# A change to a kernel

A Trainium2 kernel in Tile for eight cores. Each change is traced through the code before it is run; then its result is given, and at the end why.

## The inputs

From the reference program:

~~~python
D_MODEL = 2048
BATCH = 1
SEQ = 512
DEPTH = 1
GRID_W = 64
CTX_LEN = 256
CHUNK = 128
ROWS_PER_CHUNK = CHUNK // GRID_W
MIX_W = D_MODEL
A_WIDTH = MIX_W // 2
A_HEADS = 8
A_HEAD_DIM = A_WIDTH // A_HEADS
B_WIDTH = MIX_W - A_WIDTH
B_HEADS = 4
B_DV = B_WIDTH // B_HEADS
B_DK = B_DV // 2
B_KEY_W = B_HEADS * B_DK
GATE_RANK = 16
GATE_TAU = 16.0
FFN_HIDDEN = -(-8 * D_MODEL // (3 * 256)) * 256
P_IN = 2 * A_WIDTH + 2 * B_KEY_W + 2 * B_WIDTH + 2 * GATE_RANK
EPS = 1e-6
kernel_name = 'hybrid_gmlp_gla_prefix_dit'
_drawn_inputs = setup_float32
def setup_float32(seed: int = 0) -> dict:
    key = jax.random.key(0)
    ks = iter(jax.random.split(key, 32))
    f32 = jnp.float32
    def nrm(shape, scale=1.0):
        return jax.random.normal(next(ks), shape, f32) * scale
    def gain(shape):
        return 1.0 + nrm(shape, 0.05)
    L = DEPTH
    return {
        'x': nrm((BATCH, SEQ, D_MODEL)),
        'c': nrm((BATCH, D_MODEL)),
        'ctx': nrm((BATCH, CTX_LEN, D_MODEL)),
        'c_ctx': nrm((D_MODEL,)),
        'w_mod': nrm((L, D_MODEL, 6 * D_MODEL), 0.5 * D_MODEL ** -0.5),
        'b_mod': nrm((L, 6 * D_MODEL), 0.01),
        'g_pre_mix': gain((L, D_MODEL)),
        'g_post_mix': gain((L, D_MODEL)),
        'g_pre_ffn': gain((L, D_MODEL)),
        'g_post_ffn': gain((L, D_MODEL)),
        'w_in': nrm((L, D_MODEL, P_IN), D_MODEL ** -0.5),
        'gmlp_ln_g': gain((L, A_WIDTH)),
        'gmlp_ln_b': nrm((L, A_WIDTH), 0.01),
        'gmlp_ws': nrm((L, A_HEADS, CHUNK, CHUNK), CHUNK ** -0.5),
        'gmlp_bs': gain((L, A_HEADS, CHUNK)),
        'gla_wd2_fwd': nrm((L, GATE_RANK, B_KEY_W), GATE_RANK ** -0.5),
        'gla_bd_fwd': nrm((L, B_KEY_W), 0.1),
        'gla_wd2_bwd': nrm((L, GATE_RANK, B_KEY_W), GATE_RANK ** -0.5),
        'gla_bd_bwd': nrm((L, B_KEY_W), 0.1),
        'gla_out_g': gain((L, B_WIDTH)),
        'w_out': nrm((L, MIX_W, D_MODEL), MIX_W ** -0.5),
        'w_ffn_in': nrm((L, D_MODEL, 2 * FFN_HIDDEN), D_MODEL ** -0.5),
        'w_ffn_out': nrm((L, FFN_HIDDEN, D_MODEL), FFN_HIDDEN ** -0.5),
    }
def setup_float32(seed=0):
    import zlib
    import numpy as np
    out = dict(_drawn_inputs(seed))
    spreads = {}
    factors = {'ctx': 2.773,
     'c_ctx': 4.233,
     'b_mod': 3.519,
     'g_post_mix': 3.499,
     'g_pre_ffn': 2.853,
     'g_post_ffn': 3.79,
     'gmlp_ln_g': 6.208,
     'gmlp_ln_b': 64.0,
     'gmlp_bs': 6.447,
     'gla_wd2_fwd': 3.473,
     'gla_bd_fwd': 8.0,
     'gla_wd2_bwd': 2.837,
     'gla_bd_bwd': 8.0,
     'gla_out_g': 6.951}
    for name, (base, spread) in spreads.items():
        noise = np.random.default_rng([zlib.crc32(name.encode()), seed]).standard_normal(out[name].shape)
        drawn = base * np.exp(spread * noise) if base else spread * noise
        out[name] = __import__('jax').numpy.asarray(drawn.astype(out[name].dtype))
    for name, factor in factors.items():
        out[name] = (out[name] * factor).astype(out[name].dtype)
    return out
def setup_inputs():
    return {k: jnp.asarray(v).astype(jnp.bfloat16) for k, v in setup_float32(0).items()}
~~~

## The kernel

This version passes the check below. Parts that the changes do not touch are left out, as marked.

~~~python
import contextlib
import numpy as np
import concourse.bass as bass
from concourse import mybir
BF = mybir.dt.bfloat16
F32 = mybir.dt.float32
AF = mybir.ActivationFunctionType
OP = mybir.AluOpType
ORDERED = {mybir.EngineType.Activation, mybir.EngineType.SP, mybir.EngineType.Pool, mybir.EngineType.PE}
RG = [list(range(8))]
D = 2048
KT = 16
EPS = 1e-6
CLAMP = 38.0
HID = 704
DBG = {}
def input_shard_spec():
    return {"w_ffn_out": (None, None, ("core_a", "core_b", "hbm"))}
def _decay_tables():
    t = np.arange(128)
    tabs = np.zeros((128, 2, 640), np.float32)
    for d in range(2):
        def span(lo, hi):
            return ((t >= lo) & (t < hi)).astype(np.float32)
        for i in range(128):
            if d == 0:
                a = span(i + 1, 64) if i < 64 else span(64, i + 1)
                s = (i // 64) * 64
                b = span(i + 1, s + 32) if i < s + 32 else span(s + 32, i + 1)
                iq, ik = span(0, i + 1), span(i + 1, 128)
                m = (i // 32) * 32 + 16
                dd = span(m, i + 1) if i >= m else -span(i + 1, m)
            else:
                a = span(64, i) if i >= 64 else span(i, 64)
                s = (i // 64) * 64
                b = span(s + 32, i) if i >= s + 32 else span(i, s + 32)
                iq, ik = span(i, 128), span(0, i)
                m = (i // 32) * 32 + 16
                dd = span(i, m) if i < m else -span(m, i)
            tabs[:, d, i] = a
            tabs[:, d, 128 + i] = b
# ... lines 42 to 45 left out
def _consts():
    ident = np.eye(128, dtype=np.float32)
    j = np.arange(128)[:, None]
    i = np.arange(128)[None, :]
    maskf = (j <= i).astype(np.float32)
    maskb = (j >= i).astype(np.float32)
# ... lines 52 to 59 left out
C_ID, C_REP, C_TAB = 0, 128, 256
C_TOT = C_TAB + 1280
C_MF = C_TOT + 2
C_W = C_MF + 256
class Mem:
    def __init__(self, pool):
        self.pool, self.n = pool, 0
    def at(self, off, shape, dt, name):
        return self.pool.tile(list(shape), dt, name=name, tag=name, offset=off)
def kernel(tc, ins, outs):
# ... lines 70 to 81 left out
    with tc.sbuf_pool(name="small", bufs=1) as sm, tc.sbuf_pool(name="big", bufs=1) as bigp, \
            tc.psum_pool(name="psum", bufs=8) as pp, contextlib.ExitStack() as order:
        order.enter_context(tc.manual_schedule(engines=ORDERED))
        def ps(shape, dt=F32):
            return pp.tile(list(shape), dt, name="ps", tag="ps")
        def t(shape, dt, name, bufs=None):
            if bufs:
                return sm.tile(list(shape), dt, name=name, tag=name, bufs=bufs)
            return sm.tile(list(shape), dt, name=name, tag=name)
        big = Mem(bigp)
        mm = nc.tensor.matmul
        R1 = 0
        R2 = R1 + 22528
        R3 = R2 + 22528
        R4 = R3 + 24576
        R5 = R4 + 32768
        R6 = R5 + 40960
        R7 = R6 + 16384
        wm2 = big.at(R4, [128, 3, KT, 256], BF, "wm2")
        xT = big.at(R3, [128, KT, 768], BF, "xT")
        win = big.at(R2, [128, KT, 544], BF, "win")
        wug = big.at(R7, [128, KT, 256], BF, "wug")
        wm1 = [[big.at(R5 + 8192 * kh + 4096 * m, [128, 8, 256], BF, "wm1%d%d" % (kh, m)) for m in range(2)] for kh in range(2)]
        PCS = ((0, 4), (4, 8), (8, 12), (12, 14), (14, 16))
        xg = [big.at(R5 + 16384 + 1536 * a, [128, 8, b - a, 96], BF, "xg%d" % q) for q, (a, b) in enumerate(PCS)]
        xown = big.at(R1, [96, D], BF, "xown")
        junk = big.at(R1 + 4096, [96, 1024], BF, "junk")
        junk2 = big.at(R1 + 6144, [96, 1024], BF, "junk2")
        azs = [big.at(R1 + 8192 + 2048 * i, [128, 512], F32, "az%d" % i) for i in range(3)]
        dT = big.at(R1 + 14336, [33, 768], BF, "dT")
        WA = [big.at(R1 + 6144 + 1024 * w, [128, KT, 32], BF, "WA%d" % w) for w in range(2)]
        xsb = [big.at(R1 + 15872 + 192 * a, [128, b - a, 96], BF, "xsb%d" % q) for q, (a, b) in enumerate(PCS)]
        cst = t([128, C_W], BF, "cst")
        rows = t([40, 128], BF, "rows")
        rowb = t([3, 256], BF, "rowb")
        ident = cst[:, C_ID:C_ID + 128]
        tabs = cst[:, C_TAB:C_TAB + 1280].rearrange("p (d m) -> p d m", d=2)
        wmod = ins["w_mod"]
        bmod = ins["b_mod"]
        xd, cd = ins["x"], ins["ctx"]
        wi = ins["w_in"]
        W_D, W_K, W_VV, W_V, W_Q = 0, 32, 160, 288, 416
        def ldw(dst0, n, src, parts=1):
            kn = KT // parts
            for p in range(parts):
                dma(out=win[:, kn * p:kn * p + kn, dst0:dst0 + n], in_=wi[0, 128 * kn * p:128 * kn * (p + 1), src].rearrange("(k p) c -> p k c", p=128))
        def ldm(kh, m):
            dma(out=wm1[kh][m][:], in_=wmod[0, 1024 * kh:1024 * kh + 1024, bass.ds(pid * 256 + 2048 * m, 256)].rearrange("(k p) c -> p k c", p=128))
        adma = nc.scalar.dma_start
        adma(out=win[:, :, W_D:W_D + 32], in_=wi[0, :, 5120:5152].rearrange("(k p) c -> p k c", p=128))
        adma(out=rows[0:16, :], in_=ins["c"][0, :].rearrange("(k p) -> k p", p=128))
        adma(out=rows[16:32, :], in_=ins["c_ctx"][:].rearrange("(k p) -> k p", p=128))
        adma(out=cst[:, 0:256], in_=ctab[:, 0:256])
        dma(out=xown[0:64, :], in_=xd[0, bass.ds(pid * 64, 64), :])
        dma(out=xown[64:96, :], in_=cd[0, bass.ds(pid * 32, 32), :])
        ldm(0, 0)
        ldm(0, 1)
        dma(out=rowb[0:2, :], in_=bmod[0, 0:4096].rearrange("(m c) -> m c", c=2048)[:, bass.ds(pid * 256, 256)])
        dma(out=rowb[2:3, :], in_=ins["g_pre_mix"][:, bass.ds(pid * 256, 256)])
        ldm(1, 0)
        wd2s = t([33, 256], BF, "wd2s")
        nc.vector.memset(wd2s[:], 0.0)
        hcol = bass.ds((pid // 2) * 128, 128)
        dma(out=wd2s[0:16, 0:128], in_=ins["gla_wd2_fwd"][0, :, hcol])
        dma(out=wd2s[16:32, 128:256], in_=ins["gla_wd2_bwd"][0, :, hcol])
        dma(out=wd2s[32:33, 0:128], in_=ins["gla_bd_fwd"][:, hcol])
        dma(out=wd2s[32:33, 128:256], in_=ins["gla_bd_bwd"][:, hcol])
        ldm(1, 1)
        def ldk(q, n):
            dma(out=win[:, 4 * q:4 * q + 4 * n, W_K:W_K + 128], in_=wi[0, 512 * q:512 * q + 512 * n, bass.ds((pid // 2) * 128 + 2560, 128)].rearrange("(k p) c -> p k c", p=128))
        ldk(0, 1)
        ws = t([128, 128], BF, "ws")
        lbrow = t([1, 128], BF, "lbrow")
        bs = t([1, 128], BF, "bs")
        psel = t([32, 4, 128], BF, "psel")
        rowb2 = t([9, 256], BF, "rowb2")
        xres = t([128, 4, 256], BF, "xres")
        wout = t([128, KT, 256], BF, "wout")
        modT = t([128, 8, 8], F32, "modT")
        mpar = t([128, 2, 256], F32, "mpar")
        ssall = t([32, 128], BF, "ssall")
        eps_t = t([128, 1], F32, "eps_t")
        nc.vector.memset(eps_t[:], EPS)
        half_t = t([128, 4], F32, "half_t")
        nc.vector.memset(half_t[:], -0.5)
        ones_t = t([128, 128], BF, "ones_t")
        nc.vector.memset(ones_t[:], 1.0)
        ones = ones_t[:]
        sel4 = t([128, 7], BF, "sel4")
        nc.vector.memset(sel4[:], 0.0)
        nc.vector.memset(sel4[:, 3:4], 1.0)
        def rsqrt(dst, src, n=1):
            nc.gpsimd.tensor_tensor(out=dst, in0=src, in1=half_t[0:src.shape[0], 0:n], op=OP.pow)
        c1 = tc.collective(replica_groups=RG, shared_outs=[modT[:], ssall[:], dT[0:32, :]] + [q[:] for q in xg], sems=8)
        cc = c1.__enter__()
        s_mod, s_ss = cc.sems[0:2]
        s_x = cc.sems[2:7]
        s_d = cc.sems[7]
        nc.vector.memset(dT[32:33, :], 1.0)
        lnexp = lambda: nc.scalar.preload_act_table_set("natural_log_exp_and_others")
        lnexp()
        ss = t([96, 2], F32, "ss")
        nc.scalar.activation(junk[:], xown[:, 0:1024], AF.Square, accum_out=ss[:, 0:1])
        nc.vector.tensor_tensor_reduce(out=junk2[:], in0=xown[:, 1024:2048], in1=xown[:, 1024:2048], scale=1.0, scalar=0.0, op0=OP.mult, op1=OP.add, accum_out=ss[:, 1:2])
        ms = t([96, 1], F32, "ms")
        nc.vector.tensor_tensor(out=ms[:], in0=ss[:, 0:1], in1=ss[:, 1:2], op=OP.add)
        rs = t([96, 1], F32, "rs")
        nc.scalar.activation(rs[:], ms[:], AF.Ln, scale=1.0 / D, bias=eps_t[0:96, :])
        nc.scalar.activation(rs[:], rs[:], AF.Exp, scale=-0.5)
        diag = t([96, 96], BF, "diag")
        nc.vector.tensor_scalar(out=diag[:], in0=ident[0:96, 0:96], scalar1=rs[:], scalar2=None, op0=OP.mult)
        qA = [big.at(R6 + 512 * d, [128, 4, 64], BF, "qA%d" % d) for d in range(2)]
        qB = [big.at(R6 + 1024 + 512 * d, [128, 4, 2, 32], BF, "qB%d" % d) for d in range(2)]
        kA = [big.at(R6 + 2048 + 1024 * d, [128, 4, 128], BF, "kA%d" % d) for d in range(2)]
        kB = [big.at(R6 + 4096 + 2048 * d, [128, 4, 2, 128], BF, "kB%d" % d) for d in range(2)]
        kD = [big.at(R6 + 8192 + 4096 * d, [128, 4, 4, 128], BF, "kD%d" % d) for d in range(2)]
        for d in range(2):
            for z in (kA, kB, kD):
                nc.gpsimd.memset(z[d][:], 0.0)
        pcr = ps([128, 32], BF)
        nc.tensor.transpose(pcr[:], rows[0:32, :], ident[0:32, 0:32])
# ... lines 203 to 205 left out
        pwm = ps([128, 256])
        def warm(n):
            for i in range(n):
                mm(pwm[:], lhsT=ident, rhs=cst[:, 0:256], start=True, stop=True)
# ... lines 210 to 215 left out
        nc.vector.tensor_copy(xsb[0][:], xch[0][:])
        nc.scalar.copy(xsb[1][:], xch[1][:])
        nc.vector.tensor_copy(xsb[2][:], xch[2][:])
        nc.scalar.copy(xsb[3][:], xch[3][:, 0:2, :])
        nc.scalar.copy(xsb[4][:], xch[3][:, 2:4, :])
        def modulate(k):
            R, h = k // 2, k % 2
            q = min(k // 4, 3) + (k >= 14)
            src = xg[q][:, :, k - PCS[q][0], :]
            for (c0, c1_, w, s0, s1) in ((0, 256, 1, 64, 96), (256, 768, 0, 0, 64)):
                dst = xT[:, k, c0:c1_].rearrange("p (r c) -> p r c", r=8)
                sc, sh = modT[:, R, 4 * h + w:4 * h + w + 1], modT[:, R, 4 * h + 2 + w:4 * h + 3 + w]
                if w == 0 or (k > 7 and k not in (8, 12, 14)) or k % 4 == 3:
                    nc.vector.tensor_scalar(out=dst, in0=src[:, :, s0:s1], scalar1=sc, scalar2=sh, op0=OP.mult, op1=OP.add)
                else:
                    nc.scalar.activation(dst, src[:, :, s0:s1], AF.Identity, scale=sc, bias=sh)
        def send_x(q):
            inc = cc.remote_dma_broadcast_einops(xg[q][:].rearrange("p r k c -> p r (k c)"), xsb[q][:].rearrange("p k c -> p (k c)"), remote_sem=s_x[q], repeat="R p f -> S p R f")
            cc.wait_inc(s_x[q], inc, acquire=[xg[q][:]])
        send_x(0)
        prb = ps([128, 2, 4], BF)
        for h in range(2):
            nc.tensor.transpose(prb[:, h, 0:3], rowb[:, 128 * h:128 * h + 128], ident[0:3, 0:3])
        colb = t([128, 2, 3], F32, "colb")
        nc.vector.tensor_copy(colb[:], prb[:, :, 0:3])
        NW = [[[0, 0], [0, 0]], [[0, 0], [5, 0]]]
        pm = [[ps([128, 2]) for h in range(2)] for m in range(2)]
        for kh in range(2):
            for m in (0, 1):
                for h in range(2):
                    warm(NW[kh][m][h])
                    for k in range(8):
                        mm(pm[m][h][:], lhsT=wm1[kh][m][:, k, 128 * h:128 * h + 128], rhs=cs[:, :, 8 * kh + k], start=(kh == 0 and k == 0), stop=(kh == 1 and k == 7))
        msend = t([128, 2, 2, 2], F32, "msend")
        b1 = t([128, 2], F32, "b1")
        nc.vector.tensor_scalar(out=b1[:], in0=colb[:, :, 1], scalar1=1.0, scalar2=None, op0=OP.add)
        for h in range(2):
            nc.vector.tensor_scalar(out=msend[:, h, 1, :], in0=pm[0][h][:], scalar1=colb[:, h, 0:1], scalar2=None, op0=OP.add)
            nc.vector.tensor_scalar(out=msend[:, h, 0, :], in0=pm[1][h][:], scalar1=b1[:, h:h + 1], scalar2=colb[:, h, 2:3], op0=OP.add, op1=OP.mult)
        inc = cc.remote_dma_broadcast_einops(modT[:], msend[:].rearrange("p h s c -> p (h s c)"), remote_sem=s_mod, repeat="R p f -> S p R f")
        cc.wait_inc(s_mod, inc, acquire=[modT[:]])
        send_x(1)
        nc.gpsimd.memset(win[0:1, 4, W_K:W_K + 1], 0.0)
        ldk(1, 1)
        mview = modT[:].rearrange("p R (h s w) -> p (R h) s w", h=2, s=2)
        wdw = win[:, :, W_D:W_D + 32]
        Sbf = t([128, KT, 2], BF, "Sbf")
        nc.vector.tensor_tensor(out=WA[0][:], in0=wdw, in1=mview[:, :, 0, 0].unsqueeze(2).to_broadcast([128, KT, 32]), op=OP.mult)
        nc.gpsimd.tensor_tensor(out=WA[1][:], in0=wdw, in1=mview[:, :, 0, 1].unsqueeze(2).to_broadcast([128, KT, 32]), op=OP.mult)
        nc.vector.tensor_copy(Sbf[:], mview[:, :, 1, :])
        modulate(0)
        pd = ps([32, 98])
        qof = [q for q, (a, b) in enumerate(PCS) for _ in range(a, b)]
        for k in range(KT):
            mm(pd[:, 96:98], lhsT=win[:, k, W_D:W_D + 32], rhs=Sbf[:, k, :], start=(k == 0), stop=(k == KT - 1))
        for (w, lo, hi) in ((0, 0, 64), (1, 64, 96)):
            for k in range(KT):
                mm(pd[:, lo:hi], lhsT=WA[w][:, k, :], rhs=xsb[qof[k]][:, k - PCS[qof[k]][0], lo:hi], start=(k == 0), stop=(k == KT - 1))
        dS = t([32, 2], F32, "dS")
        dsb = t([32, 96], BF, "dsb")
        nc.vector.tensor_copy(dS[:], pd[:, 96:98])
        nc.vector.tensor_scalar(out=dsb[:, 0:64], in0=pd[:, 0:64], scalar1=dS[:, 0:1], scalar2=None, op0=OP.add)
        nc.vector.tensor_scalar(out=dsb[:, 64:96], in0=pd[:, 64:96], scalar1=dS[:, 1:2], scalar2=None, op0=OP.add)
        inc = 0
        for (lo, hi, c0, c1_) in ((0, 64, 256, 768), (64, 96, 0, 256)):
            inc += cc.remote_dma_broadcast_einops(dT[0:32, c0:c1_].rearrange("p (r c) -> p r c", r=8), dsb[:, lo:hi], remote_sem=s_d, repeat="R p f -> S p R f")
        cc.wait_inc(s_d, inc, acquire=[dT[0:32, :]])
        send_x(2)
        nc.gpsimd.memset(win[0:1, 8, W_K:W_K + 1], 0.0)
        ldk(2, 1)
        ldk(3, 1)
        modulate(1)
        modulate(2)
        send_x(3)
        send_x(4)
        nc.gpsimd.memset(cst[0:1, 256:257], 0.0)
        dma(out=cst[:, 256:C_W], in_=ctab[:, 256:C_W])
        ldw(W_Q, 128, bass.ds((pid // 2) * 128 + 2048, 128))
        ldw(W_VV, 128, bass.ds(pid * 128 + 3072, 128))
        dma(out=ws[:], in_=ins["gmlp_ws"][0, bass.ds(pid, 1), :, :].rearrange("o i j -> (o i) j"))
        dma(out=lbrow[:], in_=ins["gmlp_ln_b"][:, bass.ds(pid * 128, 128)])
        dma(out=bs[:], in_=ins["gmlp_bs"][0, bass.ds(pid, 1), :])
        dma(out=psel[:], in_=pstab[bass.ds(pid, 1), :, :, :].rearrange("o a n b -> (o a) n b"))
        ldw(W_V, 128, bass.ds(pid * 128 + 1024, 128))
        dma(out=rowb2[0:4, :], in_=bmod[0, 4096:12288].rearrange("(m c) -> m c", c=2048)[:, bass.ds(pid * 256, 256)])
        for m, nm in enumerate(("g_post_mix", "g_pre_ffn", "g_post_ffn")):
            dma(out=rowb2[4 + m:5 + m, :], in_=ins[nm][:, bass.ds(pid * 256, 256)])
        dma(out=rowb2[7:8, 0:128], in_=ins["gla_out_g"][:, bass.ds(pid * 128, 128)])
        dma(out=rowb2[8:9, 0:128], in_=ins["gmlp_ln_g"][:, bass.ds(pid * 128, 128)])
        dma(out=wug[:, :, 0:128], in_=wi[0, :, bass.ds(pid * 128, 128)].rearrange("(k p) c -> p k c", p=128))
        dma(out=wug[:, :, 128:256], in_=wi[0, :, bass.ds(pid * 128 + 4096, 128)].rearrange("(k p) c -> p k c", p=128))
        dma(out=xres[:], in_=xd[0, :, bass.ds(pid * 256, 256)].rearrange("(t p) c -> p t c", p=128))
        def ldm2(m, k0, k1):
            dma(out=wm2[:, m, k0:k1, :], in_=wmod[0, 128 * k0:128 * k1, bass.ds(pid * 256 + 2048 * (m + 2), 256)].rearrange("(k p) c -> p k c", p=128))
        ldm2(0, 0, KT)
        ldm2(1, 0, KT)
        dma(out=wout[:], in_=ins["w_out"][0, :, bass.ds(pid * 256, 256)].rearrange("(k p) c -> p k c", p=128))
        GOFF = R5
        E1 = [big.at(GOFF + 4096 * d, [128, 4, 4, 128], BF, "E1%d" % d) for d in range(2)]
        EDq = [big.at(GOFF + 8192 + 1024 * d, [128, 4, 128], BF, "EDq%d" % d) for d in range(2)]
        EDk = [big.at(GOFF + 10240 + 1024 * d, [128, 4, 128], BF, "EDk%d" % d) for d in range(2)]
        qD = [big.at(GOFF + 12288 + 1024 * d, [128, 4, 128], BF, "qD%d" % d) for d in range(2)]
        qI = [big.at(GOFF + 14336 + 1024 * d, [128, 4, 128], BF, "qI%d" % d) for d in range(2)]
        kI = [big.at(GOFF + 16384 + 1536 * d, [128, 6, 128], BF, "kI%d" % d) for d in range(2)]
        kIN = [big.at(GOFF + 19456 + 1536 * d, [128, 6, 128], BF, "kIN%d" % d) for d in range(2)]
        scS = [big.at(GOFF + 22528 + 1024 * d, [128, 4, 128], BF, "scS%d" % d) for d in range(2)]
        Sf = [[big.at(GOFF + 28672 + 2048 * d + 512 * n, [128, 128], F32, "Sf%d%d" % (d, n)) for n in range(4)] for d in range(2)]
        Sb = [big.at(GOFF + 25600 + 1024 * d, [128, 4, 128], BF, "Sb%d" % d) for d in range(2)]
        Sc = [big.at(GOFF + 24576 + 512 * d, [128, 128], F32, "Sc%d" % d) for d in range(2)]
        EC = big.at(GOFF + 27648, [128, 2, 2, 128], BF, "EC")
        Dc = [big.at(GOFF + 28672 + 2048 * d, [128, 4, 128], F32, "Dc%d" % d) for d in range(2)]
        la = big.at(GOFF + 32768, [128, 6, 256], BF, "la")
        kT = big.at(GOFF + 35840, [128, 768], BF, "kT")
        vv = big.at(GOFF + 37376, [128, 6, 128], BF, "vv")
        qT = big.at(GOFF + 38912, [128, 512], BF, "qT")
        def proj(w0, c0, c1_):
            p = ps([128, c1_ - c0])
            for k in range(KT):
                mm(p[:], lhsT=win[:, k, w0:w0 + 128], rhs=xT[:, k, c0:c1_], start=(k == 0), stop=(k == KT - 1))
            return p
        for k in range(3, 8):
            modulate(k)
        warm(4)
        pkx_, pkc_ = ps([128, 512]), ps([128, 256])
        def kproj(ka, kb):
            for (pd, c0, c1_) in ((pkc_, 0, 256), (pkx_, 256, 768)):
                for k in range(ka, kb):
                    mm(pd[:], lhsT=win[:, k, W_K:W_K + 128], rhs=xT[:, k, c0:c1_], start=(k == 0), stop=(k == KT - 1))
        pls = [ps([128, 512]) for pr in range(3)]
        zm = big.at(R1 + 4096, [128, 512], F32, "zm")
        def la_pl(pr):
            for c in range(2):
                n = 2 * pr + c
                mm(pls[pr][:, 256 * c:256 * c + 256], lhsT=dT[:, 128 * n:128 * n + 128], rhs=wd2s[:], start=True, stop=True)
        def la_abs(pr):
            nc.scalar.activation(azs[pr][:], pls[pr][:], AF.Abs)
        def la_exp(pr):
            nc.scalar.activation(azs[pr][:], azs[pr][:], AF.Exp, scale=-1.0)
        def la_ln(pr):
            nc.scalar.activation(azs[pr][:], azs[pr][:], AF.Ln, bias=1.0)
            nc.vector.scalar_tensor_tensor(out=la[:, 2 * pr:2 * pr + 2, :].rearrange("p n c -> p (n c)"), in0=pls[pr][:], scalar=0.0, in1=azs[pr][:], op0=OP.min, op1=OP.subtract)
        kproj(0, 4)
        kproj(4, 8)
        for pr in (1, 2, 0):
            la_pl(pr)
        la_abs(1)
        la_abs(2)
        modulate(8)
        la_abs(0)
        la_exp(1)
        for k in range(9, 12):
            modulate(k)
        la_exp(2)
        la_ln(1)
        kproj(8, 12)
        modulate(12)
        modulate(13)
        la_ln(2)
        la_exp(0)
        kproj(12, 14)
        modulate(14)
        modulate(15)
        la_ln(0)
        kproj(14, 16)
        nc.scalar.copy(kT[:, 0:256], pkc_[:])
        nc.vector.tensor_copy(kT[:, 256:768], pkx_[:])
        pk = proj(W_Q, 256, 768)
        nc.vector.tensor_scalar(out=qT[:], in0=pk[:], scalar1=128.0 ** -0.5, scalar2=None, op0=OP.mult)
        pv = ps([128, 2, 128])
        for n in range(2):
            for k in range(KT):
                mm(pv[:, n, :], lhsT=xT[:, k, 128 * n:128 * n + 128], rhs=win[:, k, W_VV:W_VV + 128], start=(k == 0), stop=(k == KT - 1))
        nc.vector.tensor_copy(vv[:, 0:2, :], pv[:])
        tot = t([128, 2, 6], F32, "tot")
        kTv = kT[:].rearrange("p (n i) -> p n i", n=6)
        kx = kTv[:, 2:6, :]
        qx = qT[:].rearrange("p (n i) -> p n i", n=4)
        vg = t([128, 4, 128], F32, "vg")
        def mul(o, a, b):
            nc.vector.tensor_tensor(out=o, in0=a, in1=b, op=OP.mult)
        def e1(d, n):
            pe = ps([128, 512])
            mm(pe[:], lhsT=la[:, 2 + n, 128 * d:128 * d + 128], rhs=tabs[:, d, 0:512], start=True, stop=True)
            nc.scalar.activation(E1[d][:, n, :, :].rearrange("p g i -> p (g i)"), pe[:], AF.Exp)
        def ed(d):
            pdd = ps([128, 4, 128])
            for n in range(4):
                mm(pdd[:, n, :], lhsT=la[:, 2 + n, 128 * d:128 * d + 128], rhs=tabs[:, d, 512:640], start=True, stop=True)
            nc.vector.tensor_scalar(out=Dc[d][:], in0=pdd[:], scalar1=CLAMP, scalar2=-CLAMP, op0=OP.min, op1=OP.max)
            nc.scalar.activation(EDq[d][:], Dc[d][:], AF.Exp)
            nc.scalar.activation(EDk[d][:], Dc[d][:], AF.Exp, scale=-1.0)
        def vtile(n):
            pv = ps([128, 256])
            c0 = 256 + 128 * n
            for k in range(KT):
                mm(pv[:], lhsT=xT[:, k, c0:c0 + 128], rhs=win[:, k, W_VV:W_VV + 256], start=(k == 0), stop=(k == KT - 1))
            nc.vector.tensor_copy(vv[:, 2 + n, :], pv[:, 0:128])
            return lambda: nc.scalar.activation(vg[:, n, :], pv[:, 128:256], AF.Gelu_apprx_tanh)
        def muls(d):
            ql, kl = (64, 0) if d == 0 else (0, 64)
            mul(kI[d][:, 2:6, :], kx, E1[d][:, :, 3, :])
            mul(qI[d][:], qx, E1[d][:, :, 2, :])
            mul(qA[d][:], qx[:, :, ql:ql + 64], E1[d][:, :, 0, ql:ql + 64])
            mul(kA[d][:, :, kl:kl + 64], kx[:, :, kl:kl + 64], E1[d][:, :, 0, kl:kl + 64])
            for b in range(2):
                q0 = 64 * b + (32 if d == 0 else 0)
                k0 = 64 * b + (0 if d == 0 else 32)
                mul(qB[d][:, :, b, :], qx[:, :, q0:q0 + 32], E1[d][:, :, 1, q0:q0 + 32])
                mul(kB[d][:, :, b, k0:k0 + 32], kx[:, :, k0:k0 + 32], E1[d][:, :, 1, k0:k0 + 32])
            mul(qD[d][:], qx, EDq[d][:])
            for b in range(4):
                mul(kD[d][:, :, b, 32 * b:32 * b + 32], kx[:, :, 32 * b:32 * b + 32], EDk[d][:, :, 32 * b:32 * b + 32])
        pt_ = ps([128, 2, 6])
        for d in range(2):
            for n in range(6):
                mm(pt_[:, d, n:n + 1], lhsT=la[:, n, 128 * d:128 * d + 128], rhs=cst[:, C_TOT:C_TOT + 1], start=True, stop=True)
        nc.scalar.activation(tot[:], pt_[:], AF.Exp)
        pc = ps([128, 2, 2, 128])
        for d in range(2):
            for n in range(2):
                mm(pc[:, d, n, :], lhsT=la[:, n, 128 * d:128 * d + 128], rhs=tabs[:, d, 384:512], start=True, stop=True)
        nc.scalar.activation(EC[:], pc[:], AF.Exp)
        for d in range(2):
            mul(kI[d][:, 0:2, :], kTv[:, 0:2, :], EC[:, d, :, :])
        for n in range(4):
            e1(0, n)
        order.close()
        order.enter_context(tc.manual_schedule(engines=ORDERED | {mybir.EngineType.DVE}))
        ed(0)
        for n in range(4):
            e1(1, n)
        ed(1)
        muls(0)
        vact0 = vtile(0)
        muls(1)
        vact1 = vtile(1)
        prb2 = ps([128, 2, 16], BF)
        nc.tensor.transpose(prb2[:, 0, 0:9], rowb2[:, 0:128], ident[0:9, 0:9])
        nc.tensor.transpose(prb2[:, 1, 0:7], rowb2[0:7, 128:256], ident[0:7, 0:7])
        colb2 = t([128, 9, 2], F32, "colb2")
        nc.vector.tensor_copy(colb2[:, 0:7, :].rearrange("p m h -> p h m"), prb2[:, :, 0:7])
        nc.vector.tensor_copy(colb2[:, 7:9, 0], prb2[:, 0, 7:9])
        def trans(d):
            ptr = ps([128, 8, 128], BF)
            need = [0, 1] + ([2, 3, 4] if d == 0 else [3, 4, 5])
            for n in need:
                nc.tensor.transpose(ptr[:, n, :], kI[d][:, n, :], ident)
            lo, hi = need[2], need[4] + 1
            nc.scalar.copy(kIN[d][:, 0:2, :], ptr[:, 0:2, :])
            nc.scalar.copy(kIN[d][:, lo:hi, :], ptr[:, lo:hi, :])
        corder = [[0, 1], [1, 0]]
        xorder = [[0, 1, 2, 3], [3, 2, 1, 0]]
        pkx = []
        def kv(d, n):
            mm(pkx[d][:, n, :], lhsT=kIN[d][:, 2 + n, :], rhs=vv[:, 2 + n, :], start=True, stop=True)
        def ctx_state(d):
            pkc = ps([128, 2, 128])
            for n in range(2):
                mm(pkc[:, n, :], lhsT=kIN[d][:, n, :], rhs=vv[:, n, :], start=True, stop=True)
            pkx.append(ps([128, 4, 128]))
            for n in (0, 1, 2) if d == 0 else (2, 1):
                kv(d, n)
            nc.scalar.copy(Sc[d][:], pkc[:, corder[d][0], :])
            nc.vector.scalar_tensor_tensor(out=Sf[d][xorder[d][0]][:], in0=Sc[d][:], scalar=tot[:, d, corder[d][1]:corder[d][1] + 1], in1=pkc[:, corder[d][1], :], op0=OP.mult, op1=OP.add)
        def state_bf(d, n):
            if d == 0:
                nc.gpsimd.tensor_copy(Sb[d][:, n, :], Sf[d][n][:])
            else:
                nc.scalar.copy(Sb[d][:, n, :], Sf[d][n][:])
        def states(d):
            for ii in range(3):
                n, m = xorder[d][ii:ii + 2]
                nc.vector.scalar_tensor_tensor(out=Sf[d][m][:], in0=Sf[d][n][:], scalar=tot[:, d, 2 + n:3 + n], in1=pkx[d][:, n, :], op0=OP.mult, op1=OP.add)
                state_bf(d, m)
        def scores(d):
            psc = ps([128, 4, 128])
            for n in range(4):
                for b in range(4):
                    mm(psc[:, n, 32 * b:32 * b + 32], lhsT=kD[d][:, n, b, :], rhs=qD[d][:, n, 32 * b:32 * b + 32], start=(n == 0 and b == 0), stop=False)
                for b in range(2):
                    q0 = 64 * b + (32 if d == 0 else 0)
                    mm(psc[:, n, q0:q0 + 32], lhsT=kB[d][:, n, b, :], rhs=qB[d][:, n, b, :], start=False, stop=False)
                ql = 64 if d == 0 else 0
                mm(psc[:, n, ql:ql + 64], lhsT=kA[d][:, n, :], rhs=qA[d][:, n, :], start=False, stop=(n == 3))
            msk = cst[:, C_MF + 128 * d:C_MF + 128 * d + 128].unsqueeze(1).to_broadcast([128, 4, 128])
            nc.vector.tensor_tensor(out=scS[d][:], in0=psc[:], in1=msk, op=OP.mult)
        uT = t([128, 4, 128], BF, "uT")
        gh = t([128, 4, 128], BF, "gh")
        G = t([128, 4, 128], F32, "G")
        pug = {}
        def ug(n, j, k0=0, k1=KT, fill=None):
            if k0 == 0:
                pug[n, j] = ps([128, 128])
            c0 = 256 + 128 * n
            for k in range(k0, k1):
                mm(pug[n, j][:], lhsT=wug[:, k, 128 * j:128 * j + 128], rhs=xT[:, k, c0:c0 + 128], start=(k == 0), stop=(k == KT - 1))
                if fill:
                    next(fill)
        def uact(n):
            nc.scalar.activation(uT[:, n, :], pug[n, 0][:], AF.Gelu_apprx_tanh)
        def gact(n):
            nc.scalar.activation(gh[:, n, :], pug[n, 1][:], AF.Tanh, scale=0.5)
            nc.vector.scalar_tensor_tensor(out=G[:, n, :], in0=gh[:, n, :], scalar=1.0, in1=pug[n, 1][:], op0=OP.add, op1=OP.mult)
        def steps(g, n=100):
            for _ in range(n):
                if next(g, "end") == "end":
                    return
        st = t([128, 4, 6], F32, "st")
        def bn(n):
            nc.vector.bn_stats(st[:, n, :], vg[:, n, :])
        wf = ins["w_ffn_in"]
        wfih = [big.at(r, [128, 8, 2 * HID], BF, "wfi%d" % i) for i, r in enumerate((R1, R2))]
        def ldwfi(h, q, part):
            ks = 1024 * h + 512 * q
            for (o, n, so) in (((0, 352, 0),), ((768, 352, 8 * HID),),
                               ((352, 352, 352),), ((1120, 288, 8 * HID + 352), (704, 64, 8 * HID + 640)))[part]:
                dma(out=wfih[h][:, 4 * q:4 * q + 4, o:o + n], in_=wf[0, ks:ks + 512, bass.ds(pid * HID + so, n)].rearrange("(k p) c -> p k c", p=128))
        def gated_ldwfi(*pieces):
            h, q, part = pieces[0]
            o = (0, 768, 352, 1120)[part]
            nc.gpsimd.memset(wfih[h][0:1, 4 * q:4 * q + 4, o:o + 1], 0.0)
            for p in pieces:
                ldwfi(*p)
# ... lines 539 to 562 left out
        vact2()
        nc.scalar.copy(wsum[:], pws[:])
        state_bf(1, 3)
        states(0)
# ... lines 567 to 570 left out
        bsb = t([128, 128], F32, "bsb")
        nc.scalar.copy(bsb[:], pb[:])
        for tt in range(4):
            nc.scalar.activation(t([128, 256], BF, "nj", bufs=2)[:], xres[:, tt, :], AF.Square, scale=D ** -0.5, accum_out=sums[:, tt, 3:4])
# ... lines 575 to 578 left out
        outgh = t([128, 1], F32, "outgh")
        nc.vector.tensor_scalar(out=outgh[:], in0=colb2[:, 7, 0:1], scalar1=0.5, scalar2=None, op0=OP.mult)
        def vstat(lo, hi):
            for n in range(lo, hi):
                nc.vector.bn_aggr(mv[:, n, :], st[:, n, :])
            nc.vector.tensor_scalar(out=vr[:, lo:hi], in0=mv[:, lo:hi, 1], scalar1=EPS, scalar2=None, op0=OP.add)
            rsqrt(vr2[:, lo:hi], vr[:, lo:hi], hi - lo)
        def vnorm(lo, hi):
            for n in range(lo, hi):
                nc.vector.tensor_scalar(out=vn[:, n, :], in0=vg[:, n, :], scalar1=mv[:, n, 0:1], scalar2=vr2[:, n:n + 1], op0=OP.subtract, op1=OP.mult)
# ... lines 589 to 598 left out
        def mod2(pm_, wt):
            for h in range(2):
                for k in range(KT):
                    mm(pm_[:, h:h + 1], lhsT=wt[:, k, 128 * h:128 * h + 128], rhs=cs[:, 0, k:k + 1], start=(k == 0), stop=(k == KT - 1))
                    if k % 2:
                        yield
        pos = [ps([128, 2, 128]) for i in range(2)]
        sq = big.at(GOFF, [128, 512], BF, "sq")
        pss = ps([4, 128])
        for m in (1, 0):
            for n in (2 * m + 1, 2 * m):
                pon = pos[m][:, n % 2, :]
                for d in range(2):
                    mm(pon, lhsT=vv[:, 2 + n, :], rhs=scS[d][:, n, :], start=(d == 0), stop=False)
                for d in range(2):
                    mm(pon, lhsT=Sb[d][:, n, :], rhs=qI[d][:, n, :], start=False, stop=(d == 1))
# ... lines 615 to 617 left out
        for n in (3, 2, 1, 0):
            mm(pss[:], lhsT=sel4[:, 3 - n:7 - n], rhs=sq[:, 128 * n:128 * n + 128], start=(n == 3), stop=(n == 0))
        ssm = big.at(GOFF + 6144, [4, 128], BF, "ssm")
        nc.vector.tensor_copy(ssm[:], pss[:])
        inc = cc.remote_dma_broadcast_einops(ssall[:], ssm[:], remote_sem=s_ss, repeat="R p f -> S (R p) f")
# ... lines 623 to 631 left out
        def split(col):
            nc.vector.tensor_copy(hl[:, 0, :], col)
            nc.vector.tensor_tensor(out=hl[:, 1, :], in0=col, in1=hl[:, 0, :], op=OP.subtract)
        def row_bcast(dst):
            pb_ = ps([128, 2, 128])
            for h in range(2):
                for i in range(2):
                    mm(pb_[:, h, :], lhsT=hl[:, i, h:h + 1].to_broadcast([128, 128]), rhs=ident, start=(i == 0), stop=(i == 1))
            nc.scalar.copy(dst, pb_[:].rearrange("p h c -> p (h c)"))
        oR = big.at(GOFF + 1024, [128, 4, 128], F32, "oR")
        rb = big.at(GOFF + 3072, [128, 512], F32, "rb")
        psr = [ps([128, 128]), ps([128, 384])]
        pa = [ps([128, 128]), ps([128, 384])]
        def part(p, lo, hi):
            return p[0][:] if lo == 0 else p[1][:, 128 * lo - 128:128 * hi - 128]
        for lo, hi in ((0, 1), (1, 4)):
            for n in range(lo, hi):
# ... lines 649 to 653 left out
        def mix(lo, hi):
            nc.vector.scalar_tensor_tensor(out=a1[:, lo:hi, :], in0=part(pa, lo, hi).rearrange("p (n i) -> p n i", i=128), scalar=colb2[:, 8, 0:1], in1=bsb[:].unsqueeze(1).to_broadcast([128, hi - lo, 128]), op0=OP.mult, op1=OP.add)
        def gate(n):
            nc.vector.tensor_tensor(out=ab[:, n, 0, :], in0=a1[:, n, :], in1=uT[:, n, :], op=OP.mult)
            nc.vector.tensor_tensor(out=ab[:, n, 1, :], in0=oR[:, n, :], in1=G[:, n, :], op=OP.mult)
# ... lines 659 to 696 left out
        def send_y(tt, cc, sem):
            inc = cc.remote_dma_broadcast_einops(yall[tt][:].rearrange("p r s c -> p r (s c)"), ab[:, tt, :, :].rearrange("p s c -> p (s c)"), remote_sem=sem, repeat="R p f -> S p R f")
            cc.wait_inc(sem, inc, acquire=[yall[tt][:]])
        def y_chain(tt, cc, sem_s, sem_h):
# ... lines 701 to 717 left out
            sr = t([128, 4], F32, "sr", bufs=2)
            nc.vector.tensor_reduce(out=sr[:], in_=sg[:, tt, :, :].rearrange("p r f -> p f r"), axis=mybir.AxisListType.X, op=OP.add)
            q = t([128, 2], F32, "q", bufs=2)
            r1, r2 = t([128, 1], F32, "r1", bufs=2), t([128, 1], F32, "r2", bufs=2)
# ... lines 722 to 728 left out
            hb = hbs[tt % 2]
            nc.vector.tensor_scalar(out=hb[:], in0=x1[:, tt, :], scalar1=r2[:], scalar2=None, op0=OP.mult)
            yield
            hs = hss[tt % 2]
# ... lines 733 to 745 left out
            def hmul(pq, off):
                for k in range(KT):
                    mm(pq, lhsT=wfih[k // 8][:, k % 8, off:off + 128], rhs=hall[tt][:, k // 2, k % 2, :], start=(k == 0), stop=(k == KT - 1))
# ... lines 749 to 763 left out
        def send_hid(tt, cc, sem):
            inc = cc.remote_dma_broadcast_einops(hida[tt][:, 0:40, :].rearrange("p (r i) c -> p r (i c)", r=8), hown[tt][:, 0:5, :].rearrange("p i c -> p (i c)"), remote_sem=sem, repeat="R p f -> S p R f")
            for j in range(4):
                inc += cc.remote_dma_broadcast_einops(hida[tt][:, 40 + j, :], hown[tt][64 + 16 * j:80 + 16 * j, 5, :], remote_sem=sem, repeat="R p f -> S (R p) f")
            cc.wait_inc(sem, inc, acquire=[hida[tt][:]])
        c1.__exit__(None, None, None)
        with tc.collective(replica_groups=RG, shared_outs=[sg[:, :, 0:8, :]] + [r[:] for r in yall] + [h[:] for h in hall], sems=12) as cc:
            s_y, s_s, s_h = cc.sems[0:4], cc.sems[4:8], cc.sems[8:12]
            C = [y_chain(tt, cc, s_s[tt], s_h[tt]) for tt in range(4)]
            F = [ffn_in_tile(tt) for tt in range(4)]
            A, A2, B, Q1, Q2, H, T = (lambda tt: next(C[tt]),) * 7
            def AA(tt):
                A(tt)
                A2(tt)
            def Q(tt):
                Q1(tt)
                Q2(tt)
# ... lines 781 to 833 left out
            wm3 = big.at(R7, [128, KT, 256], BF, "wm3")
            nc.gpsimd.memset(wm3[0:1, 0, 0:1], 0.0)
            dma(out=wm3[:], in_=wmod[0, :, bass.ds(pid * 256 + 2048 * 5, 256)].rearrange("(k p) c -> p k c", p=128))
            nc.gpsimd.memset(wfo[0:1, :, 0:1], 0.0)
            wfv = ins["w_ffn_out"][0].rearrange("(r h) c -> r h c", r=8)
            for r in range(8):
# ... lines 840 to 855 left out
        def f_chain(tt, cc, sem_s, sem_o):
# ... lines 857 to 867 left out
            r3 = t([128, 1], F32, "r3", bufs=2)
            nc.vector.tensor_reduce(out=r3[:], in_=sg3[:, tt, :], axis=mybir.AxisListType.X, op=OP.add)
            nc.scalar.activation(r3[:], r3[:], AF.Ln, scale=1.0 / D, bias=eps_t[:])
            nc.scalar.activation(r3[:], r3[:], AF.Exp, scale=-0.5)
# ... lines 872 to 881 left out
        with tc.collective(replica_groups=RG, shared_outs=[sg3[:]] + [h[:] for h in hida] + [o[:] for o in ofin], sems=13) as cc:
# ... lines 883 to 889 left out
            O = [f_chain(tt, cc, s_3[tt], s_o[tt:tt + 1] if tt < 3 else s_o[3:5]) for tt in range(4)]
# ... lines 891 to 895 left out
~~~

## The check

Each version is built for the chip and then run in the instruction-level simulator with its race detector on. The run must end, and the outputs must be finite and agree with the reference within bounds. A version can fail by a data race, a semaphore race, a deadlock, NaN or inf, wrong values, a read of memory that it has not written, or a refusal by the build. The simulator fills memory that was never written with NaN and refuses most reads of bytes that still belong to an earlier tile. Tile gives a tile its slot at its first write; tiles of one tag take their slots in the order in which the code first writes them, while other ready work may be reordered; a deadlock over slots is found when the kernel is built.

## Change 1, to the kernel above

~~~diff
--- before.py
+++ after.py
@@ -139,6 +139,7 @@
         dma(out=rowb[0:2, :], in_=bmod[0, 0:4096].rearrange("(m c) -> m c", c=2048)[:, bass.ds(pid * 256, 256)])
         dma(out=rowb[2:3, :], in_=ins["g_pre_mix"][:, bass.ds(pid * 256, 256)])
         ldm(1, 0)
+        ldm(1, 1)
         wd2s = t([33, 256], BF, "wd2s")
         nc.vector.memset(wd2s[:], 0.0)
         hcol = bass.ds((pid // 2) * 128, 128)
@@ -146,7 +147,6 @@
         dma(out=wd2s[16:32, 128:256], in_=ins["gla_wd2_bwd"][0, :, hcol])
         dma(out=wd2s[32:33, 0:128], in_=ins["gla_bd_fwd"][:, hcol])
         dma(out=wd2s[32:33, 128:256], in_=ins["gla_bd_bwd"][:, hcol])
-        ldm(1, 1)
         def ldk(q, n):
             dma(out=win[:, 4 * q:4 * q + 4 * n, W_K:W_K + 128], in_=wi[0, 512 * q:512 * q + 512 * n, bass.ds((pid // 2) * 128 + 2560, 128)].rearrange("(k p) c -> p k c", p=128))
         ldk(0, 1)
@@ -257,13 +257,18 @@
         send_x(1)
         nc.gpsimd.memset(win[0:1, 4, W_K:W_K + 1], 0.0)
         ldk(1, 1)
+        ldk(2, 1)
+        order.close()
+        order.enter_context(tc.manual_schedule(engines=ORDERED | {mybir.EngineType.DVE}))
         mview = modT[:].rearrange("p R (h s w) -> p (R h) s w", h=2, s=2)
         wdw = win[:, :, W_D:W_D + 32]
         Sbf = t([128, KT, 2], BF, "Sbf")
         nc.vector.tensor_tensor(out=WA[0][:], in0=wdw, in1=mview[:, :, 0, 0].unsqueeze(2).to_broadcast([128, KT, 32]), op=OP.mult)
         nc.gpsimd.tensor_tensor(out=WA[1][:], in0=wdw, in1=mview[:, :, 0, 1].unsqueeze(2).to_broadcast([128, KT, 32]), op=OP.mult)
         nc.vector.tensor_copy(Sbf[:], mview[:, :, 1, :])
-        modulate(0)
+        for k in range(4):
+            modulate(k)
+        warm(14)
         pd = ps([32, 98])
         qof = [q for q, (a, b) in enumerate(PCS) for _ in range(a, b)]
         for k in range(KT):
@@ -281,11 +286,8 @@
             inc += cc.remote_dma_broadcast_einops(dT[0:32, c0:c1_].rearrange("p (r c) -> p r c", r=8), dsb[:, lo:hi], remote_sem=s_d, repeat="R p f -> S p R f")
         cc.wait_inc(s_d, inc, acquire=[dT[0:32, :]])
         send_x(2)
-        nc.gpsimd.memset(win[0:1, 8, W_K:W_K + 1], 0.0)
-        ldk(2, 1)
+        nc.gpsimd.memset(win[0:1, 12, W_K:W_K + 1], 0.0)
         ldk(3, 1)
-        modulate(1)
-        modulate(2)
         send_x(3)
         send_x(4)
         nc.gpsimd.memset(cst[0:1, 256:257], 0.0)
@@ -324,7 +326,7 @@
         Sc = [big.at(GOFF + 24576 + 512 * d, [128, 128], F32, "Sc%d" % d) for d in range(2)]
         EC = big.at(GOFF + 27648, [128, 2, 2, 128], BF, "EC")
         Dc = [big.at(GOFF + 28672 + 2048 * d, [128, 4, 128], F32, "Dc%d" % d) for d in range(2)]
-        la = big.at(GOFF + 32768, [128, 6, 256], BF, "la")
+        la = big.at(R1, [128, 6, 256], BF, "la")
         kT = big.at(GOFF + 35840, [128, 768], BF, "kT")
         vv = big.at(GOFF + 37376, [128, 6, 128], BF, "vv")
         qT = big.at(GOFF + 38912, [128, 512], BF, "qT")
@@ -333,9 +335,8 @@
             for k in range(KT):
                 mm(p[:], lhsT=win[:, k, w0:w0 + 128], rhs=xT[:, k, c0:c1_], start=(k == 0), stop=(k == KT - 1))
             return p
-        for k in range(3, 8):
+        for k in range(4, 8):
             modulate(k)
-        warm(4)
         pkx_, pkc_ = ps([128, 512]), ps([128, 256])
         def kproj(ka, kb):
             for (pd, c0, c1_) in ((pkc_, 0, 256), (pkx_, 256, 768)):
@@ -377,15 +378,6 @@
         modulate(15)
         la_ln(0)
         kproj(14, 16)
-        nc.scalar.copy(kT[:, 0:256], pkc_[:])
-        nc.vector.tensor_copy(kT[:, 256:768], pkx_[:])
-        pk = proj(W_Q, 256, 768)
-        nc.vector.tensor_scalar(out=qT[:], in0=pk[:], scalar1=128.0 ** -0.5, scalar2=None, op0=OP.mult)
-        pv = ps([128, 2, 128])
-        for n in range(2):
-            for k in range(KT):
-                mm(pv[:, n, :], lhsT=xT[:, k, 128 * n:128 * n + 128], rhs=win[:, k, W_VV:W_VV + 128], start=(k == 0), stop=(k == KT - 1))
-        nc.vector.tensor_copy(vv[:, 0:2, :], pv[:])
         tot = t([128, 2, 6], F32, "tot")
         kTv = kT[:].rearrange("p (n i) -> p n i", n=6)
         kx = kTv[:, 2:6, :]
@@ -411,17 +403,21 @@
                 mm(pv[:], lhsT=xT[:, k, c0:c0 + 128], rhs=win[:, k, W_VV:W_VV + 256], start=(k == 0), stop=(k == KT - 1))
             nc.vector.tensor_copy(vv[:, 2 + n, :], pv[:, 0:128])
             return lambda: nc.scalar.activation(vg[:, n, :], pv[:, 128:256], AF.Gelu_apprx_tanh)
-        def muls(d):
-            ql, kl = (64, 0) if d == 0 else (0, 64)
+        def mulk(d):
+            kl = 0 if d == 0 else 64
             mul(kI[d][:, 2:6, :], kx, E1[d][:, :, 3, :])
+            mul(kA[d][:, :, kl:kl + 64], kx[:, :, kl:kl + 64], E1[d][:, :, 0, kl:kl + 64])
+            for b in range(2):
+                k0 = 64 * b + (0 if d == 0 else 32)
+                mul(kB[d][:, :, b, k0:k0 + 32], kx[:, :, k0:k0 + 32], E1[d][:, :, 1, k0:k0 + 32])
+        def mulq(d):
+            ql = 64 if d == 0 else 0
             mul(qI[d][:], qx, E1[d][:, :, 2, :])
             mul(qA[d][:], qx[:, :, ql:ql + 64], E1[d][:, :, 0, ql:ql + 64])
-            mul(kA[d][:, :, kl:kl + 64], kx[:, :, kl:kl + 64], E1[d][:, :, 0, kl:kl + 64])
             for b in range(2):
                 q0 = 64 * b + (32 if d == 0 else 0)
-                k0 = 64 * b + (0 if d == 0 else 32)
                 mul(qB[d][:, :, b, :], qx[:, :, q0:q0 + 32], E1[d][:, :, 1, q0:q0 + 32])
-                mul(kB[d][:, :, b, k0:k0 + 32], kx[:, :, k0:k0 + 32], E1[d][:, :, 1, k0:k0 + 32])
+        def muld(d):
             mul(qD[d][:], qx, EDq[d][:])
             for b in range(4):
                 mul(kD[d][:, :, b, 32 * b:32 * b + 32], kx[:, :, 32 * b:32 * b + 32], EDk[d][:, :, 32 * b:32 * b + 32])
@@ -435,19 +431,30 @@
             for n in range(2):
                 mm(pc[:, d, n, :], lhsT=la[:, n, 128 * d:128 * d + 128], rhs=tabs[:, d, 384:512], start=True, stop=True)
         nc.scalar.activation(EC[:], pc[:], AF.Exp)
+        nc.scalar.copy(kT[:, 0:256], pkc_[:])
+        nc.vector.tensor_copy(kT[:, 256:768], pkx_[:])
         for d in range(2):
             mul(kI[d][:, 0:2, :], kTv[:, 0:2, :], EC[:, d, :, :])
         for n in range(4):
             e1(0, n)
-        order.close()
-        order.enter_context(tc.manual_schedule(engines=ORDERED | {mybir.EngineType.DVE}))
+        mulk(0)
+        pk = proj(W_Q, 256, 768)
+        nc.vector.tensor_scalar(out=qT[:], in0=pk[:], scalar1=128.0 ** -0.5, scalar2=None, op0=OP.mult)
         ed(0)
         for n in range(4):
             e1(1, n)
+        mulq(0)
         ed(1)
-        muls(0)
+        muld(0)
+        pv = ps([128, 2, 128])
+        for n in range(2):
+            for k in range(KT):
+                mm(pv[:, n, :], lhsT=xT[:, k, 128 * n:128 * n + 128], rhs=win[:, k, W_VV:W_VV + 128], start=(k == 0), stop=(k == KT - 1))
+        nc.vector.tensor_copy(vv[:, 0:2, :], pv[:])
+        mulk(1)
+        mulq(1)
+        muld(1)
         vact0 = vtile(0)
-        muls(1)
         vact1 = vtile(1)
         prb2 = ps([128, 2, 16], BF)
         nc.tensor.transpose(prb2[:, 0, 0:9], rowb2[:, 0:128], ident[0:9, 0:9])
~~~

### Trace

1. Hunks in order.
 - `ldm(1, 1)` moves ahead of the `wd2s` loads on the same queue (tile `wm1[1][1]`, R5+12288).
 - `ldk(2, 1)` moves up behind `ldk(1, 1)`. The manual schedule is closed and reopened with DVE. `modulate(0..3)` come before `pd`, and `warm(14)` is added.
 - The gate memset moves from `win[0:1, 8, ...]` to `win[0:1, 12, ...]`. The later `modulate(1)` and `modulate(2)` go.
 - `la` moves from GOFF+32768 to R1.
 - The later loop is `range(4, 8)`, and `warm(4)` goes.
 - The `kT` copies, the `pk` projection and the context `pv` move later.
 - `muls` is split into `mulk`, `mulq` and `muld`, which are interleaved with `e1` and `ed`. The later order switch goes.

2. `ldm(1, 1)`: its destination is written nowhere else, and its readers are the `kh=1, m=1` matmuls. The `wd2s` loads follow `nc.vector.memset(wd2s[:], 0.0)` as before, and that memset still precedes them in the code. Tile derives the write-after-write edge. Closed.

3. The `win` gates. `ldk(1,1)` writes `win[:, 4:8, 32:160]`, `ldk(2,1)` writes k 8..11, and `ldk(3,1)` writes k 12..15. The new memset hits k=12, column 32, partition 0, which `ldk(3,1)` then overwrites. Could a zero survive at k=12? The memset stands before `ldk(3, 1)` in the code, on overlapping bytes, so Tile orders the load after it. Without its memset, k=8 is simply loaded once. The first readers are `kproj(8, 12)` and `kproj(12, 14)`, both later. Closed.

4. DVE in code order from here: can it stall on data that depends on itself, across cores? New DVE order: WA[0], Sbf, modulate(0..3), dS, dsb, then modulate(4..7).
 - For k=0..3, `q = min(k // 4, 3) + (k >= 14)` gives 0, so only `xg[0]` and `modT` are needed.
 - Every core issues `send_x(0)` and the `s_mod` broadcast before this point, from `xsb[0]` and `msend`, which need no remote x and no dT.
 - The dT send waits on `dsb`, hence on x0 and mod only. `send_x(2..4)` come after the dT send on every core, and their first consumers are `modulate(8)` (q=2), `modulate(12)` (q=3) and `modulate(14)` (q=4), all after `dsb` on DVE.
 - `modulate(4)` needs `send_x(1)`, which precedes dT.
 No cycle across cores.

5. The ACT side of modulate(0..2): the branch `w == 0 or ... or k % 4 == 3` puts the w=1 part of k=0,1,2 on ACT and k=3 wholly on DVE. Each `(c0, c1_)` range of `xT[:, k]` is written once: 0..3 here, 4..7 in the new loop, 8..15 as before. No k is lost or doubled.

6. `warm(14)` writes `pwm` with `ident` and `cst[:, 0:256]`, both loaded early. The later write to `cst[:, 256:C_W]` touches other columns. The last use of `pwm` is now before `pd`, where it used to be after it, so that slot is held for less time.

7. `la` at R1: [128,6,256] BF is 3072 bytes per partition, range R1+0..3072. Printed neighbours: `xown` R1+0..4096, `junk` and `zm` from +4096, `WA` +6144..8192, `azs` from +8192, `dT` +14336, `xsb` +15872. Only `xown` overlaps before it.
 - Readers of `xown` seen are the two square sums. Lines 203-215 are partly left out, but they come before the `xsb` copies and so before `la`'s first write. Its slot therefore waits only for earlier work.
 - After it, `wfih[0]` starts at R1 with 8*1408*2 = 22528 bytes. Its writers `ldwfi` and `gated_ldwfi` are defined after `vtile(1)`, so every load stands in code after the last `la` readers, `e1(1, 3)` and `ed(1)`. The slot waits for those PE reads, which never wait on a later Pool memset.

8. Why the move matters: `xg` spans R5+16384..R5+40960. The old `la`, at +32768..35840, lay over xg2 (28672..34816) and xg3 (34816..37888). With DVE in order, `la_ln(1)` stands before `modulate(12)`, which reads xg3, so the old place would have had the first `la` write wait on a later DVE instruction. At R1 that does not arise.
 Do other tiles still have this fault? `kT` +35840..37376 (xg3), `vv` +37376..38912 (xg3/xg4), `qT` +38912..39936 (xg4), `EC` +27648..28672 (xg1), `Dc` +28672..32768 (xg2) and `kI` from +16384 (xg0) are all written after `modulate(15)`. `E1` and `EDq` lie over `wm1`, whose matmuls are long done. Closed.

9. PSUM slots: eight of tag `ps`. `pkc_` and `pkx_` now live past `pt_` and `pc`. At `la_pl(0)` the live tiles are pkc_, pkx_ and three pls, which is 5. Even counting pt_ and pc while the pls are undrained, 7 are held. The first `pe` makes 8. The next `pe` needs a release: the pls are drained by `la_ln`, pt_ and pc by the two Exps, pkc_ and pkx_ by the copies, all placed before `e1(0, 0)` in the code and needing only earlier PE work.
 Later, `pk` is read right after its projection, each `pdd` inside `ed`, and the context `pv` before `vtile(0)`. From `pk` to `vtile(1)`, the only tiles requested and held beyond their own spot are the `vtile` ones, whose lambdas were already held. So a request always waits on earlier instructions, and no slot cycle arises.

10. Does the long-lived k accumulation break? `pkc_` and `pkx_` are separate tiles, so separate banks, each with one `start` at k=0 and one `stop` at k=15. The Trainium skill's page on PSUM says a first-matmul flag clears only its own bank and quadrants. `pls`, `pt_` and `pc` live in other banks and cannot clear those bits.

11. Reads before writes among the moved lines. `kTv`, `kx` and `qx` are views made before `kT` or `qT` is written. Views before writing already occur with `ident` and `tabs` over `cst`. First reads:
 - `kI[d][:, 0:2]` reads kT[:, 0:256] and EC, both written above it.
 - `mulk(0)` reads kx after both copies, and E1[0] after `e1(0, 0..3)`.
 - `mulq(0)` follows the `qT` write. `muld(0)` follows `ed(0)`.
 - `mulk(1)`, `mulq(1)` and `muld(1)` follow `e1(1, 3)` and `ed(1)`.
 - `trans`, `scores` and `ctx_state` are defined after all of them.

12. The split of `muls`: kI, kA, kB in `mulk`; qI, qA, qB in `mulq`; qD, kD in `muld`. Bounds agree: d=0 gives ql=64, kl=0, q0=64b+32, k0=64b; d=1 the mirror. All eight products remain, once each. The zero background of kA, kB and kD comes from the early Pool memsets, which Tile orders before these writes.

13. DVE order against ACT in `ed`: DVE clamps Dc[0], ACT exponentiates it, then DVE does mulq(0), Dc[1], muld(0). ACT runs E1[1] between the two, needing only PE. Dc[d] shares bytes with `Sf`, first written in `ctx_state`, after the Exps. No mutual wait.

14. Closing and reopening the order mid-collective: `order.close()` with the same `enter_context` line already ran inside c1, just later. The DVE order now covers only code that steps 4 to 13 found consistent with code order.

15. Weighing up: no fault is found in the printed lines. The riskiest new access is the `la` write at R1 under an in-order DVE. It is closed because `xown`'s users precede it and `wfih[0]`'s loads come after `ed(1)`. A slot deadlock from the longer life of `pkc_`/`pkx_` ranks next and is closed by the copies placed before `e1(0, n)`. The forecast is a pass, with the left-out scheduling lines as the residual doubt.

Verdict before the run: it passes the check (chance of passing: 85 in 100).

### Result

The version passed the check.

## Why change 1 passed

A near version deadlocked:

~~~text
concourse.bass_interp.DeadlockException: Deadlock detected!
Tile la_477 (needed by I-531, InstTensorScalarPtr from kernel.py::357) is waiting for a slot of tag 'la' (without tag= or offset=, a tile's tag is its name) of pool 'big' (bufs=1); live tiles on the bytes of that tag's free slots: xg3_118.
Tile wfi0_751 (needed by I-754, InstDMACopy from kernel.py::539) is waiting for a slot of tag 'wfi0' (without tag= or offset=, a tile's tag is its name) of pool 'big' (bufs=1); live tiles on the bytes of that tag's free slots: az0_123, az1_124, az2_125.
If tiles on the same bytes must be live at the same time, give one of them other bytes, for example with offset= or a larger ring window.
[cut]
~~~

From that version to this one:

~~~diff
--- before.py
+++ after.py
@@ -327,5 +327,5 @@
         EC = big.at(GOFF + 27648, [128, 2, 2, 128], BF, "EC")
         Dc = [big.at(GOFF + 28672 + 2048 * d, [128, 4, 128], F32, "Dc%d" % d) for d in range(2)]
-        la = big.at(GOFF + 32768, [128, 6, 256], BF, "la")
+        la = big.at(R1, [128, 6, 256], BF, "la")
         kT = big.at(GOFF + 35840, [128, 768], BF, "kT")
         vv = big.at(GOFF + 37376, [128, 6, 128], BF, "vv")
~~~

The riskiest point is the first write of `la` once DVE is in order. `la_ln(1)` writes it with `nc.vector.scalar_tensor_tensor`, and in code order `modulate(12)` and `modulate(13)` come after that. Both read `xg3`, `modulate(12)` partly and `modulate(13)` wholly on DVE.

At `GOFF + 32768`, `la` (6*256*2 = 3072 bytes) covers R5+32768..35840. `xg2` holds R5+28672..34816 and `xg3` R5+34816..37888, so `la` overlaps both. `xg2` is done by then, because `modulate(8)` to `modulate(11)` come before `la_ln(1)`. `xg3` is not.

The near version therefore closes a cycle: the `la` write waits for `xg3` to be released, and its readers stand behind that write on DVE. The message names `la_477`, live `xg3_118` and `I-531` from line 357, which, counted from the hunk header above, is the `nc.vector.scalar_tensor_tensor` in `la_ln`. The second wait, `wfi0_751` on `az0_123` to `az2_125`, is likely a consequence: the blocked `la_ln` calls still hold those tiles.

`la = big.at(R1, ...)` prevents it. R1..R1+3072 overlaps `xown`, used earlier, and `wfih[0]`, whose loads come after the last `la` readers.

The kernel before the change kept the old offset safely because `ORDERED` lacks DVE there, so the `modulate` calls could overtake the write. The rule, slots taken at first write with manual order kept, comes from the stated Tile rules and the message.

The trace in hindsight. The forecast was right. Step 8 decided it: it computed the overlap of the old `la` with `xg2` and `xg3` and derived the very wait that the near version's message reports.

One step overstates. Step 14, "now covers only code that steps 4 to 13 found consistent": the order reopened before `mview` also stays open past `vtile(1)`, over later code that those steps did not go through and that is partly left out. That later part was already under DVE order before the change.

Step 7 rested partly on left-out lines for the readers of `xown` and the calls of `ldwfi`. The pass settles those doubts and the slot doubt of step 9 for the build and the simulator; a chip run is not run.

To carry over. When an engine is added to a manual schedule earlier in the code, check each tile that this engine first writes on reused bytes: if a reader of the old tile stands later on the same engine, the slot wait closes a cycle.
